# A change to a kernel

A Trainium2 kernel in Tile. Each change is traced through the code before it is run; then its result is given, and at the end why.

## The inputs

From the reference program:

~~~python
D_MODEL = 1024
BATCH = 1
SEQ = 2048
DEPTH = 1
CHUNK = 64
LRU_WIDTH = 512
LRU_HEADS = 8
LRU_HEAD_DIM = LRU_WIDTH // LRU_HEADS
LRU_CONV_WIDTH = 4
LRU_C = 8.0
GMLP_WIDTH = 512
GMLP_GROUPS = 4
GMLP_GROUP_DIM = GMLP_WIDTH // GMLP_GROUPS
GMLP_BLOCK = 128
MIX_WIDTH = LRU_WIDTH + GMLP_WIDTH
IN_COLS = 2 * LRU_WIDTH + 2 * GMLP_WIDTH
D_FF = 3 * D_MODEL
FFN_CONV_WIDTH = 3
N_MOD = 6
EPS = 1e-6
kernel_name = "hybrid_rglru_gmlp_convffn_block"
_first_inputs = setup_inputs
_narrow_inputs = setup_inputs
~~~

The reference program's inputs, by name, type and shape:

~~~text
x: float32 [1, 2048, 1024]
c: float32 [1, 1024]
w_ada: float32 [1, 1024, 6144]
b_ada: float32 [1, 6144]
g_mix_pre: float32 [1, 1024]
g_mix_post: float32 [1, 1024]
w_in: float32 [1, 1024, 2048]
conv_w: float32 [1, 4, 512]
conv_b: float32 [1, 512]
w_rgate: float32 [1, 8, 64, 64]
b_rgate: float32 [1, 8, 64]
w_igate: float32 [1, 8, 64, 64]
b_igate: float32 [1, 8, 64]
lru_a: float32 [1, 512]
v_norm_g: float32 [1, 512]
v_norm_b: float32 [1, 512]
w_spatial: float32 [1, 4, 128, 128]
b_spatial: float32 [1, 4, 128]
g_lru_out: float32 [1, 512]
g_gmlp_out: float32 [1, 512]
w_out: float32 [1, 1024, 1024]
g_ffn_pre: float32 [1, 1024]
g_ffn_post: float32 [1, 1024]
w_up: float32 [1, 1024, 6144]
ffn_conv_w: float32 [1, 3, 6144]
ffn_conv_b: float32 [1, 6144]
w_down: float32 [1, 3072, 1024]
~~~

## The kernel

This version passes the check below. Parts that the changes do not touch are left out, as marked.

~~~python
from contextlib import ExitStack
import numpy as np
import concourse.bass as bass
import concourse.tile as tile
from concourse import mybir
from concourse._compat import with_exitstack
from concourse.masks import make_identity
F32 = mybir.dt.float32
F32R = mybir.dt.float32r
AF = mybir.ActivationFunctionType
ALU = mybir.AluOpType
P = 128
D = 1024
SEQ = 2048
ND = D // P
TC = 512
NC = SEQ // TC
FT = 1024
NFC = SEQ // FT
NF = 24
GROUPS = [(0, 1), (1, 1), (2, 2), (4, 2), (6, 1), (7, 1)]
EPS = 1e-6
_COLS = [("c", 8), ("b_ada", 48), ("g_mix_pre", 8), ("g_mix_post", 8), ("conv_w", 16), ("conv_b", 4),
         ("b_rgate", 4), ("b_igate", 4), ("lru_a", 4), ("g_lru_out", 4), ("g_gmlp_out", 4),
         ("g_ffn_pre", 8), ("g_ffn_post", 8), ("ffn_conv_w", 144), ("ffn_conv_b", 48), ("v_norm_g", 4)]
_OFF = {}
# ... lines 27 to 30 left out
NCOL = _n
@with_exitstack
def block_kernel(ctx: ExitStack, tc: tile.TileContext, xt, cols, rows, wada, wada_r, win_k, win_s, win_v, wgate, wsp, wout, wup, wdown, out):
    nc = tc.nc
    const = ctx.enter_context(tc.tile_pool(name="const", bufs=1))
    tp = hp = ctx.enter_context(tc.tile_pool(name="tp", bufs=36))
    wp = ctx.enter_context(tc.tile_pool(name="wp", bufs=8))
    rw = ctx.enter_context(tc.tile_pool(name="rw", bufs=4))
    lp = ctx.enter_context(tc.tile_pool(name="lp", bufs=3))
    rp = ctx.enter_context(tc.tile_pool(name="rp", bufs=6))
    sp = ctx.enter_context(tc.tile_pool(name="sp", bufs=1))
    mixer_ps = ExitStack()
    ps = mixer_ps.enter_context(tc.tile_pool(name="ps", bufs=4, space=bass.MemoryType.PSUM))
    dram = ctx.enter_context(tc.tile_pool(name="dram", bufs=1, space=bass.MemoryType.DRAM))
    vec, act, pool, pe, sync = nc.vector, nc.scalar, nc.gpsimd, nc.tensor, nc.sync
    def t4(name):
        return tp.tile([P, 2, 512], F32, tag="t4", name=name)
    def y4(name):
        return tp.tile([P, 2, 512], F32R, tag="t4", name=name)
    def h4(name):
        return hp.tile([P, 2, 512], F32R, tag="t4", name=name)
    def psum(name):
        return ps.tile([P, 2, 512], F32, tag="ps", name=name)
    banks = []
    def bank(name):
        return banks[0].tile([P, 512], F32, tag="pf", name=name) if banks else psum(name)[:, 0]
    def bc2(ap):
        return ap.unsqueeze(1).broadcast_to([P, 2, 512])
    def ks(ts, k):
        return ts[k // 2][:, k % 2]
    bg = []
    def tick():
        for g in list(bg):
            try:
                next(g)
            except StopIteration:
                bg.remove(g)
    def drain(*gens):
        for g in gens or list(bg):
            for _ in g:
                pass
            if g in bg:
                bg.remove(g)
    def start(*gens):
        bg.extend(gens)
        return gens
    def wait(n):
        for _ in range(n):
            yield
    prm = const.tile([P, NCOL], F32, name="prm")
    sync.dma_start(out=prm, in_=cols)
    def col(name, j=0):
        o = _OFF[name] + j
        return prm[:, o:o + 1]
    def colr(name, j, n):
        o = _OFF[name] + j
        return prm[:, o:o + n]
    onesf = tp.tile([P, P], F32, tag="t4", name="onesf")
    vec.memset(onesf, 1.0 / D)
    onesD = const.tile([P, P], F32R, name="onesD")
    vec.tensor_copy(out=onesD, in_=onesf)
    ident = const.tile([P, P], F32, name="ident")
    make_identity(nc, ident)
    one = const.tile([P, 1], F32, name="one")
    vec.memset(one, 1.0)
    epst = const.tile([P, 1], F32, name="epst")
    vec.memset(epst, EPS)
    mhalf = const.tile([P, 4], F32, name="mhalf")
    pool.memset(mhalf, -0.5)
    x2d = dram.tile([NFC, P, ND, FT], F32, name="x2d")
    gd = dram.tile([NFC, P, NF, FT], F32, name="gd")
    o2d = dram.tile([2, P, 4, 2, 512], F32, name="o2d")
    def split(hi, lo, src, eng, leng=None):
        if eng == "act":
            act.copy(out=hi, in_=src)
        elif eng == "pool":
            pool.tensor_scalar(out=hi, in0=src, scalar1=1.0, scalar2=0.0, op0=ALU.mult, op1=ALU.add)
        else:
            vec.tensor_copy(out=hi, in_=src)
        (leng or vec).tensor_tensor(out=lo, in0=src, in1=hi.bitcast(F32), op=ALU.subtract)
    def weight(src, shape, name, eng="act", leng=None, mk=None, ahead=200, mkraw=None):
        with tc.high_priority(offset=ahead):
            raw = mkraw(f"{name}_r") if mkraw else rw.tile(shape, F32, tag="wraw", name=f"{name}_r")
            sync.dma_start(out=raw, in_=src)
            if mk is None:
                hi = wp.tile(shape, F32R, tag="w", name=f"{name}_h")
                lo = wp.tile(shape, F32R, tag="w", name=f"{name}_l")
            else:
                hi, lo = mk(shape, f"{name}_h"), mk(shape, f"{name}_l")
            split(hi, lo, raw, eng, leng)
        return hi, lo
    kept = {}
    def weight_once(key, src, shape, name, leng):
        if key in kept:
            with tc.high_priority(offset=200):
                hi = wp.tile(shape, F32R, tag="w", name=f"{name}_h")
                lo = wp.tile(shape, F32R, tag="w", name=f"{name}_l")
# ... lines 128 to 131 left out
        kept[key] = [dram.tile(shape, F32, name=f"kept_{key[0]}{key[1]}_{q}") for q in range(2)]
# ... lines 133 to 135 left out
    def h_like(shape, name):
        return hp.tile(shape, F32R, tag="t4", name=name)
    def mm3(out, w, m, first, last):
        (wh, wl), (mh, ml) = w, m
        pe.matmul(out=out, lhsT=wh, rhs=mh, start=first, stop=False)
        pe.matmul(out=out, lhsT=wh, rhs=ml, start=False, stop=False)
        pe.matmul(out=out, lhsT=wl, rhs=mh, start=False, stop=last)
    def mm3x2(outs, w, ms, first, last):
        (wh, wl) = w
        for o, (mh, ml) in zip(outs, ms):
            pe.matmul(out=o, lhsT=wh, rhs=mh, start=first, stop=False)
            pe.matmul(out=o, lhsT=wh, rhs=ml, start=False, stop=False)
        for o, (mh, ml) in zip(outs, ms):
            pe.matmul(out=o, lhsT=wl, rhs=mh, start=False, stop=last)
    def rms_split(ssum, name, n=512):
        with tc.high_priority(offset=100):
            shl = y4(f"{name}_hl")
            split(shl[:, 0, :n], shl[:, 1, :n], ssum, "dve")
        return shl
    def rms_bcast(shl, scale, name, tag="r2", bufs=2, n=512):
        pt = bank(f"{name}_m")
        for q in range(2):
            pe.matmul(out=pt[:, :n], lhsT=onesD, rhs=shl[:, q, :n], start=(q == 0), stop=(q == 1))
        r = rp.tile([P, 512], F32, tag="r", name=f"{name}_r")
        with tc.high_priority(offset=100):
            act.activation(out=r[:, :n], in_=pt[:, :n], func=AF.Sqrt, scale=scale, bias=epst)
            vec.reciprocal(out=r[:, :n], in_=r[:, :n])
        return r
    class SumSq:
        def __init__(self, name, eng=None):
            self.acc, self.name, self.n, self.eng = None, name, 0, eng or pool
        def add(self, t):
            s = t4(f"{self.name}_s{self.n}")
            self.n += 1
            act.activation(out=s, in_=t, func=AF.Square)
            if self.acc is None:
                self.acc = s
            else:
                self.eng.tensor_tensor(out=self.acc, in0=self.acc, in1=s, op=ALU.add)
        def done(self):
            a = self.acc
            vec.tensor_tensor(out=a[:, 0], in0=a[:, 0], in1=a[:, 1], op=ALU.add)
            return rms_split(a[:, 0], self.name)
    def load_x(src, c, j, name, mk=None):
        x = mk(f"{name}_{j}") if mk else lp.tile([P, 2, 512], F32, tag="ld", name=f"{name}_{j}")
        sync.dma_start(out=x, in_=src[c // 2, :, 2 * j:2 * j + 2, (c % 2) * 512:(c % 2) * 512 + 512])
        return x
    rx = {}
    h = {}
    def x_rms(c, late=2):
        q = SumSq(f"n{c}")
        for j in range(4):
            q.add(load_x(xt, c, j, f"xq{c}"))
            yield
        yield
        hl = q.done()
        yield from wait(late)
        rx[c] = rms_bcast(hl, 1.0, f"n{c}", "rr", 4)
    def build_h(src, c, hl, s, sh, name):
        hi, lo = hl
        r = rx[c]
        for j in range(4):
            x = load_x(src, c, j, name)
            hi.append(h4(f"{name}hi{j}"))
            lo.append(h4(f"{name}lo{j}"))
            for b in range(2):
                d = 2 * j + b
                vec.scalar_tensor_tensor(out=x[:, b], in0=x[:, b], scalar=s[:, d:d + 1], in1=r, op0=ALU.mult, op1=ALU.mult)
                act.activation(out=hi[j][:, b], in_=x[:, b], func=AF.Identity, bias=sh[:, d:d + 1])
            for b in range(2):
                d = 2 * j + b
                vec.scalar_tensor_tensor(out=lo[j][:, b], in0=x[:, b], scalar=sh[:, d:d + 1], in1=hi[j][:, b].bitcast(F32), op0=ALU.add, op1=ALU.subtract)
            yield
    cact = const.tile([P, 8], F32, name="cact")
    act.activation(out=cact, in_=colr("c", 0, 8), func=AF.Silu)
    modc = const.tile([P, 48], F32, name="modc")
    modv = modc.rearrange("p (m k) -> p m k", k=8)
    bav = colr("b_ada", 0, 48).rearrange("p (m k) -> p m k", k=8)
    def ada_task(m, pause=0):
        acc = tp.tile([P, 8, P], F32, tag="t4", name=f"ada_m{m}")
        flat = acc.rearrange("p k c -> p (k c)")
        for kt in range(8):
            w = lp.tile([P, 8 * P], F32, tag="ld", name=f"wada_{m}_{kt}")
            sync.dma_start(out=w, in_=wada_r[m - 2, kt])
            if kt == 0:
                vec.tensor_scalar(out=flat, in0=w, scalar1=cact[:, 0:1], scalar2=None, op0=ALU.mult)
            else:
                vec.scalar_tensor_tensor(out=flat, in0=w, scalar=cact[:, kt:kt + 1], in1=flat, op0=ALU.mult, op1=ALU.add)
            yield from wait(1 + pause)
        yield from wait(5)
        o = modv[:, m]
        for q in range(2):
            pt = bank(f"adaps_m{m}_{q}").rearrange("p (b c) -> p b c", c=P)
            for kb in range(4):
                pe.transpose(out=pt[:, kb], in_=acc[:, 4 * q + kb], identity=ident)
            vec.tensor_reduce(out=o[:, 4 * q:4 * q + 4], in_=pt, axis=mybir.AxisListType.X, op=ALU.add)
        vec.tensor_tensor(out=o, in0=o, in1=bav[:, m], op=ALU.add)
    sm = const.tile([P, 8], F32, name="sm")
    shm = modc[:, 0:8]
    gm = const.tile([P, 8], F32, name="gm")
    sf = const.tile([P, 8], F32, name="sf")
    shf = modc[:, 24:32]
    gf = const.tile([P, 8], F32, name="gf")
    tails = const.tile([P, NC, 4, 3], F32, name="tails")
    hlast = const.tile([P, NC, 4], F32, name="hlast")
    m8sp = const.tile([P, 4], F32, name="m8sp")
    p4sp = const.tile([P, 4], F32, name="p4sp")
    def softplus():
        la = colr("lru_a", 0, 4)
        e1, e2, e3, e4, spl = [const.tile([P, 4], F32, name=f"spt{i}") for i in range(5)]
        vec.scalar_tensor_tensor(out=e1, in0=la, scalar=-1.0, in1=la, op0=ALU.mult, op1=ALU.max)
        act.activation(out=e2, in_=e1, func=AF.Exp, scale=-1.0)
        vec.tensor_scalar(out=e3, in0=e2, scalar1=2.0, scalar2=None, op0=ALU.add)
        vec.reciprocal(out=e3, in_=e3)
        vec.tensor_tensor(out=e2, in0=e2, in1=e3, op=ALU.mult)
        vec.tensor_tensor(out=e3, in0=e2, in1=e2, op=ALU.mult)
        nt = 9
        vec.tensor_scalar(out=e4, in0=e3, scalar1=1.0 / (2 * nt + 1), scalar2=1.0 / (2 * nt - 1), op0=ALU.mult, op1=ALU.add)
        for n in range(nt - 2, -1, -1):
            vec.tensor_tensor(out=e4, in0=e4, in1=e3, op=ALU.mult)
            vec.tensor_scalar(out=e4, in0=e4, scalar1=1.0 / (2 * n + 1), scalar2=None, op0=ALU.add)
        vec.tensor_tensor(out=e4, in0=e4, in1=e2, op=ALU.mult)
        vec.tensor_scalar(out=e1, in0=la, scalar1=-1.0, scalar2=0.0, op0=ALU.mult, op1=ALU.max)
        vec.scalar_tensor_tensor(out=spl, in0=e4, scalar=2.0, in1=e1, op0=ALU.mult, op1=ALU.add)
        vec.tensor_scalar(out=m8sp, in0=spl, scalar1=-8.0, scalar2=None, op0=ALU.mult)
        vec.tensor_scalar(out=p4sp, in0=spl, scalar1=4.0, scalar2=None, op0=ALU.mult)
    cm = {}
    def mixer_consts():
        graw = lp.tile([P, 8, P], F32, tag="ld", name="graw")
        sync.dma_start(out=graw, in_=wgate)
        ghi = tp.tile([P, 8, P], F32R, tag="t4", name="ghi")
        glo = tp.tile([P, 8, P], F32R, tag="t4", name="glo")
        split(ghi, glo, graw, "pool")
        vb = lp.tile([P, 2, 512], F32, tag="ld", name="vb")
        sync.dma_start(out=vb, in_=rows.partition_broadcast(P))
        bw = t4("bw")
        sync.dma_start(out=bw[:, 1], in_=wsp)
        wsT = bw[:, 1].rearrange("p (g i) -> p g i", i=P)
        vec.memset(wsT[64:P, :, 0:64], 0.0)
        pt = psum("bsp")
        for g in range(4):
            pe.matmul(out=pt[:, 0, g * P:(g + 1) * P], lhsT=vb[:, 0, g * P:(g + 1) * P], rhs=wsT[:, g], start=True, stop=True)
        vec.tensor_tensor(out=bw[:, 0], in0=pt[:, 0], in1=vb[:, 1], op=ALU.add)
        cm.update(ghi=ghi, glo=glo, bsp=bw[:, 0], wsT=wsT)
    Y, HU = {}, {}
    last = {}
    def zmm(c, out, w, k):
        hi, lo = h[c]
        mm3(out, (w[0][:, k], w[1][:, k]), (ks(hi, k), ks(lo, k)), k == 0, k == 7)
    def zblock(c, b, out):
        w = weight_once(("s", b), win_s[b], [P, 8, P], f"win{c}_{b}", pool if b % 2 else vec)
        for k in range(8):
            zmm(c, out, w, k)
    def lru_conv(c, blk, pb, ab):
        w = [col("conv_w", t * 4 + blk) for t in range(4)]
        act.activation(out=ab, in_=pb, func=AF.Identity, scale=w[3], bias=col("conv_b", blk))
        for t, s in ((2, 1), (1, 2), (0, 3)):
            vec.scalar_tensor_tensor(out=ab[:, s:], in0=pb[:, :512 - s], scalar=w[t], in1=ab[:, s:], op0=ALU.mult, op1=ALU.add)
        if c < NC - 1:
            vec.tensor_copy(out=tails[:, c, blk], in_=pb[:, 509:512])
        if c > 0:
            tl = tails[:, c - 1, blk]
            for t, s in ((2, 1), (1, 2), (0, 3)):
                vec.scalar_tensor_tensor(out=ab[:, :s], in0=tl[:, 3 - s:], scalar=w[t], in1=ab[:, :s], op0=ALU.mult, op1=ALU.add)
# ... lines 300 to 313 left out
    def lru_scan(c):
        H = HU[c][0]
# ... lines 316 to 335 left out
    def lru_gate_out(c, j, pt):
        g = t4(f"gg{c}_{j}")
        last["gelu"] = act.activation(out=g, in_=pt, func=AF.Gelu_apprx_tanh)
        return g
    def v_proj(c):
# ... lines 341 to 354 left out
        V = []
# ... lines 356 to 360 left out
    def v_norm(c, V):
        st = sp.tile([P, 4, 6], F32, tag="bst", name=f"bst{c}")
        ag = sp.tile([P, 4, 2], F32, tag="bag", name=f"bag{c}")
        rv = sp.tile([P, 4], F32, tag="rv", name=f"rv{c}")
# ... lines 365 to 367 left out
        vec.tensor_scalar(out=rv, in0=ag[:, :, 1], scalar1=EPS, scalar2=None, op0=ALU.add)
        pool.tensor_tensor(out=rv, in0=rv, in1=mhalf, op=ALU.pow)
        nm = sp.tile([P, 4], F32, tag="nm", name=f"nm{c}")
        vec.scalar_tensor_tensor(out=nm, in0=ag[:, :, 0], scalar=-1.0, in1=rv, op0=ALU.mult, op1=ALU.mult)
# ... lines 372 to 389 left out
    def mixer_z(c, first=None):
        gates = []
        if first is None:
            A = []
            for j in range(2):
                pt = psum(f"lx{c}_{j}")
                a = t4(f"xc{c}_{j}")
                for b in range(2):
                    zblock(c, 2 * j + b, pt[:, b])
                    if b:
                        for e in range(2):
                            lru_conv(c, 2 * j + e, pt[:, e], a[:, e])
                    tick()
                A.append(a)
                gates.append(lru_gates(c, j, a))
                next(gates[j])
            G = []
        else:
            A, G = first
            for j in range(2):
                gates.append(lru_gates(c, j, A[j]))
                next(gates[j])
        V = v_proj(c)
        for j in range(len(G), 2):
            pt = psum(f"lg{c}_{j}")
            for b in range(2):
                zblock(c, 4 + 2 * j + b, pt[:, b])
                tick()
            G.append(lru_gate_out(c, j, pt))
        for g in gates:
            for _ in g:
                pass
        with tc.issue_after(last["gate"].ins):
            v_norm(c, V)
        lru_scan(c)
        U = HU[c][1]
        for j in range(2):
            pool.tensor_tensor(out=HU[c][0][j], in0=HU[c][0][j], in1=G[j], op=ALU.mult)
        for j in range(2):
            pt = psum(f"u{c}_{j}")
            for b in range(2):
                zblock(c, 8 + 2 * j + b, pt[:, b])
                tick()
            u = t4(f"uu{c}_{j}")
            act.activation(out=u, in_=pt, func=AF.Gelu_apprx_tanh)
            U.append(u)
        spatial(c, V, U)
    def norm_scale(c, late=2):
        qs = []
        for tiles, name in zip(HU[c], (f"rl{c}", f"rg{c}")):
            qs.append(SumSq(name))
            for t in tiles:
                qs[-1].add(t)
            yield
        hls = [q.done() for q in qs]
        yield from wait(late)
        rs = [rms_bcast(hl, 2.0, f"r{n}{c}") for n, hl in zip("lg", hls)]
        yield
        for tiles, gname, r in zip(HU[c], ("g_lru_out", "g_gmlp_out"), rs):
            for j in range(2):
# ... lines 450 to 452 left out
                yield
    def norm_split(c):
        Y[c] = []
        mk = y4 if c == NC - 1 else h4
        for tiles, name in zip(HU[c], (f"rl{c}", f"rg{c}")):
            for j in range(2):
                yt = mk(f"{name}h{j}"), mk(f"{name}l{j}")
                split(yt[0], yt[1], tiles[j], "act")
                Y[c].append(yt)
                yield
    def mixer_norm(c, late=2):
        yield from norm_scale(c, late)
        yield from norm_split(c)
    def mixer_out(c, late=False):
        Yt = Y[c]
        O = []
        q = SumSq(f"rp{c}")
        for j in range(4):
            pt = psum(f"o{c}_{j}")
            for b in range(2):
                wh, wl = weight_once(("o", 2 * j + b), wout[2 * j + b], [P, 8, P], f"wout{c}_{j}_{b}", pool if b else vec)
                for k in range(8):
                    mm3(pt[:, b], (wh[:, k], wl[:, k]), (Yt[k // 2][0][:, k % 2], Yt[k // 2][1][:, k % 2]), k == 0, k == 7)
                tick()
            o = t4(f"oo{c}_{j}")
            act.copy(out=o, in_=pt)
            q.add(o)
            if late:
                sync.dma_start(out=o2d[c - 2, :, j], in_=o)
            else:
                O.append(o)
        return O, q
    rlate = {}
    def late_rms(c, q):
        hl = q.done()
        yield
        rlate[c] = rms_bcast(hl, 1.0, f"rp{c}")
    def late_post(c):
        r = rlate[c]
        q = SumSq(f"rq{c}")
        for j in range(4):
            x = load_x(xt, c, j, f"xr{c}")
            o = t4(f"ol{c}_{j}")
            sync.dma_start(out=o, in_=o2d[c - 2, :, j])
            for b in range(2):
                vec.scalar_tensor_tensor(out=o[:, b], in0=o[:, b], scalar=gm[:, 2 * j + b:2 * j + b + 1], in1=r, op0=ALU.mult, op1=ALU.mult)
            vec.tensor_tensor(out=o, in0=o, in1=x, op=ALU.add)
            sync.dma_start(out=x2d[c // 2, :, 2 * j:2 * j + 2, (c % 2) * 512:(c % 2) * 512 + 512], in_=o)
            q.add(o)
            yield
        hl = q.done()
        yield
        rq[c] = hl
    rq = {}
    def mixer_post(c, O, q):
        yield
        hl = q.done()
        yield from wait(2)
        r = rms_bcast(hl, 1.0, f"rp{c}")
        q = SumSq(f"rq{c}")
        for j in range(4):
            x = load_x(xt, c, j, f"xr{c}")
            for b in range(2):
                o = O[j][:, b]
                vec.scalar_tensor_tensor(out=o, in0=o, scalar=gm[:, 2 * j + b:2 * j + b + 1], in1=r, op0=ALU.mult, op1=ALU.mult)
            pool.tensor_tensor(out=O[j], in0=O[j], in1=x, op=ALU.add)
            sync.dma_start(out=x2d[c // 2, :, 2 * j:2 * j + 2, (c % 2) * 512:(c % 2) * 512 + 512], in_=O[j])
            q.add(O[j])
            yield
        yield
        hl = q.done()
        yield from wait(6)
        rx[c] = rms_bcast(hl, 1.0, f"rq{c}", "rr", 4)
    def h_task(c, rms=True):
        if rms:
            yield from x_rms(c)
            yield
        h[c] = ([], [])
        yield from build_h(xt, c, h[c], sm, shm, f"x{c}")
    wk, adat, acc0, adap = {}, {}, {}, {}
    def first_ada(kb, n):
        adat[kb] = []
        o = sum(2 * m for k, m in GROUPS if k < kb)
        for q in range(2 * n):
            t = t4(f"ada{kb}_{q}")
            sync.dma_start(out=t, in_=wada[o + q].rearrange("p (a c) -> p a c", a=2))
            t = t.rearrange("p a c -> p (a c)").rearrange("p (t c) -> p t c", c=256 * n)
            adat[kb] += [t[:, i] for i in range(4 // n)]
    def first_acc(kb, n, kts):
        for kt in kts:
            w = adat[kb][kt]
            if kb not in acc0:
                acc0[kb] = t4(f"acc0_{kb}")[:, 0, :256 * n]
                vec.tensor_scalar(out=acc0[kb], in0=w, scalar1=cact[:, kt:kt + 1], scalar2=None, op0=ALU.mult)
            else:
                vec.scalar_tensor_tensor(out=acc0[kb], in0=w, scalar=cact[:, kt:kt + 1], in1=acc0[kb], op0=ALU.mult, op1=ALU.add)
    def first_pe(kb, kts):
        adap[kb] = psum(f"adap{kb}")
        for kt in kts:
            for m in range(2):
                pe.matmul(out=adap[kb][:, m, 0:1], lhsT=adat[kb][kt][:, m * P:(m + 1) * P], rhs=cact[:, kt:kt + 1], start=(kt == kts[0]), stop=False)
        for m in range(2):
            pe.matmul(out=adap[kb][:, m, 0:1], lhsT=acc0[kb][:, m * P:(m + 1) * P], rhs=one, start=False, stop=True)
    def first_tr(kb, n):
        adap[kb] = psum(f"adap{kb}")
        for i in range(2 * n):
            last["tr"] = pe.transpose(out=adap[kb][:, 0, i * P:(i + 1) * P], in_=acc0[kb][:, i * P:(i + 1) * P], identity=ident)
    def first_mod(kb, n, half):
        o, bias = modv[:, 0:2, kb:kb + n], bav[:, 0:2, kb:kb + n]
        if half:
            vec.tensor_tensor(out=o, in0=adap[kb][:, :, 0:1], in1=bias, op=ALU.add)
        else:
            vec.tensor_reduce(out=o, in_=adap[kb][:, 0, 0:256 * n].rearrange("p (m k c) -> p m k c", k=n, c=P), axis=mybir.AxisListType.X, op=ALU.add)
            vec.tensor_tensor(out=o, in0=o, in1=bias, op=ALU.add)
        vec.scalar_tensor_tensor(out=sm[:, kb:kb + n], in0=modc[:, 8 + kb:8 + kb + n], scalar=1.0, in1=colr("g_mix_pre", kb, n), op0=ALU.add, op1=ALU.mult)
    def first_w(kb):
        raw = t4(f"wk{kb}_r").rearrange("p a c -> p (a c)")[:, :6 * P].rearrange("p (b c) -> p b c", c=P)
        sync.dma_start(out=raw, in_=win_k[kb])
        wk[kb] = [raw]
    def first_wsplit(kb):
        w = [wp.tile([P, 8, P], F32R, tag="w", name=f"wk{kb}_{t}")[:, :6] for t in ("whi", "wlo")]
        split(*w, wk[kb][0], "act", pool)
        wk[kb] = w
    def first_xr(kb, eng):
        x = ks(x0, kb)
        eng.tensor_tensor(out=x, in0=x, in1=rx[0], op=ALU.mult)
    def first_h(kb):
        if kb % 2 == 0:
            hi.append(h4(f"x0hi{kb}"))
            lo.append(h4(f"x0lo{kb}"))
        x = ks(x0, kb)
        act.activation(out=x, in_=x, func=AF.Identity, scale=sm[:, kb:kb + 1], bias=shm[:, kb:kb + 1])
        act.copy(out=ks(hi, kb), in_=x)
    def first_lo(kb):
        vec.tensor_tensor(out=ks(lo, kb), in0=ks(x0, kb), in1=ks(hi, kb).bitcast(F32), op=ALU.subtract)
    def first_z(kb, bs):
        for b in bs:
            w = wk[kb]
            mm3(fp[b // 2][:, b % 2], (w[0][:, b], w[1][:, b]), (ks(hi, kb), ks(lo, kb)), kb == 0, kb == 7)
    def first_z_after(kb):
        with tc.issue_after(last["tr"].ins):
            first_z(kb, range(6))
    def ahead(f, *a):
        with tc.high_priority(offset=40):
            f(*a)
# ... lines 598 to 608 left out
    for j, x in enumerate(x0):
        sq.append(hp.tile([P, 2, 512], F32, tag="t4", name=f"n0_s{j}"))
        act.activation(out=sq[j], in_=x, func=AF.Square)
    vec.tensor_tensor(out=sq[1], in0=sq[1], in1=sq[0], op=ALU.add)
    vec.tensor_tensor(out=sq[1], in0=sq[1], in1=sq[2], op=ALU.add)
    vec.tensor_tensor(out=sq[3][:, 0], in0=sq[3][:, 0], in1=sq[3][:, 1], op=ALU.add)
# ... lines 615 to 617 left out
    rx[0] = rp.tile([P, 512], F32, tag="r", name="n0_r")
    act.activation(out=rx[0], in_=n0[:, 0], func=AF.Sqrt, scale=1.0, bias=epst)
    vec.reciprocal(out=rx[0], in_=rx[0])
# ... lines 621 to 646 left out
    ahead(first_tr, 2, 2)
    ahead(first_mod, 2, 2, False)
    first_z_after(1)
    ahead(first_wsplit, 2)
# ... lines 651 to 655 left out
    first_z(2, range(6))
    ahead(first_xr, 4, pool)
    ahead(first_xr, 5, pool)
    ahead(first_lo, 3)
    ahead(first_acc, 4, 2, range(2, 8))
    ahead(first_tr, 4, 2)
    ahead(first_mod, 4, 2, False)
    first_z_after(3)
    ahead(first_wsplit, 4)
# ... lines 665 to 669 left out
    first_z(4, range(6))
    ahead(first_xr, 6, pool)
    ahead(first_xr, 7, pool)
    ahead(first_lo, 5)
    ahead(first_acc, 6, 1, range(3, 8))
    ahead(first_tr, 6, 1)
    ahead(first_mod, 6, 1, False)
    first_z_after(5)
    ahead(first_wsplit, 6)
# ... lines 679 to 682 left out
    ahead(first_tr, 7, 1)
    ahead(first_mod, 7, 1, False)
    first_z_after(6)
    ahead(first_wsplit, 7)
# ... lines 687 to 692 left out
    for j in range(2):
        a = t4(f"xc0_{j}")
        for b in range(2):
            lru_conv(0, 2 * j + b, fp[j][:, b], a[:, b])
        A0.append(a)
    G0 = [lru_gate_out(0, 0, fp[2])]
    ht = start(h_task(1))
    for _ in range(2):
        tick()
    m2, = start(ada_task(2, 2))
    mixer_z(0, (A0, G0))
    drain(*ht)
    for c in range(1, NC):
        nt = start(mixer_norm(0) if c == 1 else norm_split(c - 1))
        xr = start(x_rms(c + 1, 8)) if c + 1 < NC else ()
        mixer_z(c)
        drain(*xr, *nt)
        if c == 1:
            m3, = start(ada_task(3, 1))
        if c == 2:
            m4, = start(ada_task(4, 1))
        if c + 1 < NC:
            ht = start(h_task(c + 1, False), norm_scale(c, 3))
            O, q = mixer_out(c - 1)
            drain(*ht)
            if c == 1:
                drain(m2)
                vec.tensor_tensor(out=gm, in0=modc[:, 16:24], in1=colr("g_mix_post", 0, 8), op=ALU.mult)
            start(mixer_post(c - 1, O, q))
    drain()
    vec.scalar_tensor_tensor(out=sf, in0=modc[:, 32:40], scalar=1.0, in1=colr("g_ffn_pre", 0, 8), op0=ALU.add, op1=ALU.mult)
    H2 = {}
    PLAIN = 2
    hs = dram.tile([NFC, 2, 4, P, 2, 512], F32, name="hs")
    wkd = dram.tile([NF, 7, P, 2, 4, P], F32, name="wkd")
    def put(C, i, o, x):
        hl = h4(f"h{o}_{C}{i}h"), h4(f"h{o}_{C}{i}l")
        split(hl[0], hl[1], x, "act")
        H2.setdefault(C, {}).setdefault(o, [None, None])[i] = hl
    def normed(C, t, j, name):
        x = load_x(x2d, 2 * C + t, j, name)
        for b in range(2):
            d = 2 * j + b
            vec.scalar_tensor_tensor(out=x[:, b], in0=x[:, b], scalar=sf[:, d:d + 1], in1=rx[2 * C + t], op0=ALU.mult, op1=ALU.mult)
            act.activation(out=x[:, b], in_=x[:, b], func=AF.Identity, bias=shf[:, d:d + 1])
        return x
    def h2_plain(C, i):
        for q, (o, t, j) in enumerate((("11", 0, i), ("12", 0, i + 2), ("21", 1, i), ("22", 1, i + 2))):
            x = normed(C, t, j, f"xf{C}{i}{o}")
            put(C, i, o, x)
            act.dma_start(out=hs[C, i, q], in_=x)
            yield
    def h2_sums(C, i, get, plain=()):
        a21 = get(1, i, "21")
        a22 = get(1, i + 2, "22")
        if plain:
            put(C, i, "22", a22)
        yield
        vec.tensor_tensor(out=a22, in0=a22, in1=a21, op=ALU.add)
        put(C, i, "s1", a22)
        yield
        a11 = get(0, i, "11")
        if plain:
            put(C, i, "11", a11)
        yield
        vec.tensor_tensor(out=a22, in0=a22, in1=a11, op=ALU.subtract)
        put(C, i, "s2", a22)
        yield
        vec.tensor_tensor(out=a11, in0=a11, in1=a21, op=ALU.subtract)
        put(C, i, "s3", a11)
        yield
        a12 = get(0, i + 2, "12")
        if plain:
            put(C, i, "12", a12)
        yield
        vec.tensor_tensor(out=a12, in0=a12, in1=a22, op=ALU.subtract)
        put(C, i, "s4", a12)
    def from_store(C, i):
        def get(t, j, o):
            x = lp.tile([P, 2, 512], F32, tag="ld", name=f"hs{C}{i}{o}")
            sync.dma_start(out=x, in_=hs[C, i, ("11", "12", "21", "22").index(o)])
            return x
        return get
    def from_x2(C, i):
        return lambda t, j, o: normed(C, t, j, f"xf{C}{i}{o}")
    ftails = const.tile([P, 2 * NF, 2], F32, name="ftails")
    def f_tile(name):
        return tp.tile([P, FT], F32, tag="t4", name=name)
    def e_tile(name):
        return rp.tile([P, 512], F32, tag="r", name=name)
    def piece(src, name):
        t = wp.tile([P, 2, 4, P], F32R, tag="w", name=name)
        split(t[:, 0], t[:, 1], src, "act")
        return t
    def conv(C, blk, R):
        a = f_tile(f"a{C}_{blk}")
        w = [col("ffn_conv_w", t * 48 + blk) for t in range(3)]
        act.activation(out=a, in_=R, func=AF.Identity, scale=w[2], bias=col("ffn_conv_b", blk))
        for t, s in ((1, 1), (0, 2)):
            vec.scalar_tensor_tensor(out=a[:, s:], in0=R[:, :FT - s], scalar=w[t], in1=a[:, s:], op0=ALU.mult, op1=ALU.add)
        if C == 0:
            act.copy(out=ftails[:, blk], in_=R[:, FT - 2:FT])
        else:
            for t, s in ((1, 1), (0, 2)):
                vec.scalar_tensor_tensor(out=a[:, :s], in0=ftails[:, blk, 2 - s:], scalar=w[t], in1=a[:, :s], op0=ALU.mult, op1=ALU.add)
        return a
    def raw_up(C, f):
        wg, wv = [rw.tile([P, 8, P], F32, tag="wraw", name=f"wu{q}{C}_{f}") for q in "gv"]
        sync.dma_start(out=wg, in_=wup[f])
        sync.dma_start(out=wv, in_=wup[NF + f])
        return wg[:, :4], wg[:, 4:], wv[:, :4], wv[:, 4:]
    PIECES = ("11", "t1", "t2", "21", "22", "t3", "t4")
    def up_weights(C, f):
        n = f"{C}_{f}"
        w = {}
        if C == 1 and f >= PLAIN:
            with tc.high_priority(offset=200):
                for q, k in enumerate(PIECES):
                    if q % 3 == 2:
                        w[k] = rw.tile([P, 2, 4, P], F32R, tag="wraw", name=f"wr{k}_{n}")
                    else:
                        w[k] = wp.tile([P, 2, 4, P], F32R, tag="w", name=f"w{k}_{n}")
                    sync.dma_start(out=w[k].bitcast(F32), in_=wkd[f, q])
            return w
        with tc.high_priority(offset=200):
            b11, b21, b12, b22 = raw_up(C, f)
            t = lp.tile([P, 2, 4, P], F32, tag="ld", name=f"wt{n}")
            t2, t1 = t[:, 0], t[:, 1]
            w["11"] = piece(b11, f"w11_{n}")
            pool.tensor_tensor(out=t1, in0=b12, in1=b11, op=ALU.subtract)
            w["t1"] = piece(t1, f"wt1_{n}")
            pool.tensor_tensor(out=t2, in0=b22, in1=t1, op=ALU.subtract)
            w["t2"] = piece(t2, f"wt2_{n}")
            w["21"] = piece(b21, f"w21_{n}")
            pool.tensor_tensor(out=b12, in0=b22, in1=b12, op=ALU.subtract)
            w["22"] = piece(b22, f"w22_{n}")
            w["t3"] = piece(b12, f"wt3_{n}")
            pool.tensor_tensor(out=t2, in0=b21, in1=t2, op=ALU.subtract)
            w["t4"] = piece(t2, f"wt4_{n}")
        if C == 0:
            for q, k in enumerate(PIECES):
                sync.dma_start(out=wkd[f, q], in_=w[k].bitcast(F32))
        return w
    def prod(C, pt, a, w, first=True, last=True, more=False):
        for k in range(4):
            hi, lo = H2[C][a][k // 2]
            wh, wl, mh, ml = w[:, 0, k], w[:, 1, k], hi[:, k % 2], lo[:, k % 2]
            pe.matmul(out=pt, lhsT=wh, rhs=mh, start=first and not more and k == 0, stop=False, skip_group_check=more)
            pe.matmul(out=pt, lhsT=wh, rhs=ml, start=False, stop=False, skip_group_check=more)
            pe.matmul(out=pt, lhsT=wl, rhs=mh, start=False, stop=last and k == 3, skip_group_check=more)
    def gated(C, f, v, g):
        act.activation(out=g, in_=g, func=AF.Gelu_apprx_tanh)
        vec.tensor_tensor(out=g, in0=g, in1=v, op=ALU.mult)
        sync.dma_start(out=gd[C, :, f], in_=g)
    def up_plain(C, f):
        n = f"{C}_{f}"
        with tc.high_priority(offset=200):
            b11, b21, b12, b22 = raw_up(C, f)
            w = {k: piece(b, f"w{k}_{n}") for k, b in (("12", b12), ("22", b22), ("11", b11), ("21", b21))}
        R = []
        for c in "21":
            r = f_tile(f"R{c}{n}")
            for t in range(2):
                pt = bank(f"up{c}{t}{n}")
                prod(C, pt, f"{t + 1}1", w["1" + c], last=False)
                prod(C, pt, f"{t + 1}2", w["2" + c], first=False)
                act.copy(out=r[:, 512 * t:512 * t + 512], in_=pt)
            R.append(conv(C, NF * (c == "2") + f, r))
            tick()
        gated(C, f, *R)
    def up_pair(C, f):
        n = f"{C}_{f}"
        w = up_weights(C, f)
        pa = bank(f"upa{n}")
        prod(C, pa, "11", w["11"])
        m1 = e_tile(f"m1{n}")
        act.copy(out=m1, in_=pa)
        pc = bank(f"upc{n}")
        prod(C, pc, "s1", w["t1"])
        m5 = e_tile(f"m5{n}")
        act.copy(out=m5, in_=pc)
        yield
        prod(C, pa, "s2", w["t2"], more=True)
        x0 = e_tile(f"x0{n}")
        act.copy(out=x0, in_=pa)
        Rg, Rv = f_tile(f"Rg{n}"), f_tile(f"Rv{n}")
        pb = bank(f"upb{n}")
        prod(C, pb, "12", w["21"])
        vec.tensor_tensor(out=Rg[:, :512], in0=pb, in1=m1, op=ALU.add)
        prod(C, pc, "s4", w["22"], more=True)
        vec.tensor_tensor(out=Rv[:, :512], in0=pc, in1=x0, op=ALU.add)
        prod(C, pa, "s3", w["t3"], more=True)
        vec.tensor_tensor(out=Rv[:, 512:], in0=pa, in1=m5, op=ALU.add)
        v = conv(C, NF + f, Rv)
        yield
        prod(C, pa, "22", w["t4"], more=True)
        act.copy(out=Rg[:, 512:], in_=pa)
        g = conv(C, f, Rg)
        gated(C, f, v, g)
    def up_phase(C, f0, on=lambda f: None):
        before = None
        for f in range(f0, NF):
            on(f)
            g = up_pair(C, f)
            next(g)
            if before:
                drain(before)
            next(g)
            before = g
            tick()
        drain(before)
    done = []
    def down(C, t):
        n = f"{C}{t}"
        sl = slice(512 * t, 512 * t + 512)
        pts = {}
        G, W = {}, {}
        def operands(f):
            if f % 2 == 0:
                with tc.high_priority(offset=150):
                    raw = rw.tile([P, 2, 512], F32, tag="wraw", name=f"gr{n}_{f}")
                    sync.dma_start(out=raw, in_=gd[C, :, f:f + 2, sl])
                    hl = [wp.tile([P, 2, 512], F32R, tag="w", name=f"g{q}{n}_{f}") for q in "hl"]
                    split(hl[0], hl[1], raw, "act")
                for b in range(2):
                    G[f + b] = hl[0][:, b], hl[1][:, b]
            W[f] = weight(wdown[f], [P, 8, P], f"wd{n}_{f}", ahead=150)
        def mm(f, d):
            if d not in pts:
                pts[d] = bank(f"dn{n}_{d}")
            wh, wl = W[f]
            mm3(pts[d], (wh[:, d], wl[:, d]), G[f], f == 0, f == NF - 1)
        O, acc = [], []
        end = C == NFC - 1 and t == 1
        def evict(d):
            if d % 2 == 0:
                O.append(t4(f"fo{n}_{d}"))
            acc.append(e_tile(f"fs{n}_{d}"))
            act.activation(out=acc[-1], in_=pts[d], func=AF.Square)
            o = O[-1][:, d % 2]
            if end and d % 2:
                vec.tensor_copy(out=o, in_=pts[d])
            else:
                act.copy(out=o, in_=pts[d])
            if d:
                vec.tensor_tensor(out=acc[0], in0=acc[0], in1=acc[-1], op=ALU.add)
        for f in range(2):
            operands(f)
            for d in range(7):
                mm(f, d)
            tick()
        while done:
            drain(done.pop(0))
        for f in range(2):
            mm(f, 7)
        for f in range(2, NF - 2):
            operands(f)
            for d in range(8):
                mm(f, d)
            tick()
        for f in range(NF - 2, NF):
            operands(f)
        for d in range(8):
            for f in range(NF - 2, NF):
                mm(f, d)
            evict(d)
            tick()
        hl = rms_split(acc[0], f"fr{n}")
        if end:
            copied = sync.dma_start(out=out[C, :, :, sl], in_=x2d[C, :, :, sl])
        def final():
            r = rms_bcast(hl, 1.0, f"fr{n}")
            yield
            for j in range(4):
                if not end:
                    xr = lp.tile([P, 2, 512], F32, tag="ld", name=f"fx{n}_{j}")
                    sync.dma_start(out=xr, in_=x2d[C, :, 2 * j:2 * j + 2, sl])
                for b in range(2):
                    o = O[j][:, b]
                    vec.scalar_tensor_tensor(out=o, in0=o, scalar=gf[:, 2 * j + b:2 * j + b + 1], in1=r, op0=ALU.mult, op1=ALU.mult)
                if end:
                    add = pool.dma_start(out=out[C, :, 2 * j:2 * j + 2, sl], in_=O[j], accum_op=ALU.add)
                    tc.add_manual_dep(add.ins, copied.ins.name, mybir.DependencyInfo(mybir.DependencyClass.Sync, mybir.DependencyReason.DATA), reason="residual in place")
                    continue
                vec.tensor_tensor(out=O[j], in0=O[j], in1=xr, op=ALU.add)
                sync.dma_start(out=out[C, :, 2 * j:2 * j + 2, sl], in_=O[j])
                yield
        done.append(final())
    def late_chunks():
        yield from late_rms(NC - 1, q3)
        for c in (NC - 2, NC - 1):
            yield
            yield from late_post(c)
            yield
            rx[c] = rms_bcast(rq[c], 1.0, f"rq{c}")
    nt = start(mixer_norm(NC - 1, 2))
    for _ in range(2):
        tick()
    nt += start(h2_plain(0, 0))
    O, q = mixer_out(NC - 2, True)
    drain(*nt)
    lt = start(late_rms(NC - 2, q))
    nt = start(h2_plain(0, 1), h2_sums(0, 0, from_store(0, 0)))
    O, q3 = mixer_out(NC - 1, True)
    drain(*lt, *nt)
    mixer_ps.close()
    banks.append(ctx.enter_context(tc.tile_pool(name="pf", bufs=8, space=bass.MemoryType.PSUM)))
    st = start(h2_sums(0, 1, from_store(0, 1)))
    for f in range(PLAIN):
        for _ in range(2):
            tick()
        up_plain(0, f)
    drain(*st)
    up_phase(0, PLAIN, lambda f: start(late_chunks()) if f == PLAIN + 1 else None)
    drain()
    for t in range(2):
        start(h2_sums(1, t, from_x2(1, t), True), *(() if t else (ada_task(5, 1),)))
        down(0, t)
        drain()
        if t == 0:
            vec.tensor_tensor(out=gf, in0=modc[:, 40:48], in1=colr("g_ffn_post", 0, 8), op=ALU.mult)
    up_phase(1, 0, lambda f: [drain(done.pop(0)) for _ in done[:]] if f == 1 else None)
    for t in range(2):
        down(1, t)
    for g in done:
        drain(g)
_OUTS = [((NFC, P, ND, FT), "float32")]
def _layout(i):
    a = {k: np.asarray(v) for k, v in i.items()}
    x = a["x"][0]
    r = {}
    r["xt"] = x.reshape(NFC, FT, ND, P).transpose(0, 3, 2, 1)
    def cc(v):
        return np.asarray(v).reshape(-1, P).T
    parts = {"c": a["c"][0]}
    for k, _ in _COLS[1:]:
        parts[k] = a[k][0].reshape(-1)
    r["cols"] = np.concatenate([cc(parts[k]) for k, _ in _COLS], axis=1)
    r["rows"] = np.stack([a["v_norm_b"][0], a["b_spatial"][0].reshape(-1)], axis=0)
    w = a["w_ada"][0].reshape(8, P, 6, 8, P)
    first = []
    for kb, n in GROUPS:
        t = w[:, :, 0:2, kb:kb + n].transpose(1, 0, 2, 3, 4).reshape(P, 2 * n, 1024)
        first += [t[:, q] for q in range(2 * n)]
    first = np.stack(first, axis=0)
    rest = w[:, :, 2:].reshape(8, P, 4, D).transpose(2, 0, 1, 3)
    r["wada"] = first
# ... lines 1040 to 1044 left out
    g = np.zeros((2, 4, 2, 64, 2, 64), np.float32)
    for q, k in enumerate(("w_rgate", "w_igate")):
        wg = a[k][0].reshape(4, 2, 64, 64)
        for s in range(2):
# ... lines 1049 to 1052 left out
    r["wup"] = a["w_up"][0].reshape(8, P, 48, P).transpose(2, 1, 0, 3)
    r["wdown"] = a["w_down"][0].reshape(NF, P, ND, P)
    return {k: np.ascontiguousarray(v) for k, v in r.items()}
_ARGS = ["xt", "cols", "rows", "wada", "wada_r", "win_k", "win_s", "win_v", "wgate", "wsp", "wout", "wup", "wdown"]
def kernel(**inputs):
    import concourse.bacc as _bacc
    import concourse.tile as _tile
    from concourse import mybir as _mybir
    from concourse.bass_utils import run_bass_kernel_spmd as _run
    nc = _bacc.Bacc("TRN2", target_bir_lowering=False, num_devices=1, dynamic_dma_scratch_size=2048)
    lay = _layout(inputs)
    arrays, args = {}, []
    for name in _ARGS:
        a = lay[name]
        arrays[f"in_{name}_dram"] = a
        args.append(nc.dram_tensor(f"in_{name}_dram", a.shape, _mybir.dt.from_np(a.dtype), kind="ExternalInput").ap())
    for i, (shape, dtype) in enumerate(_OUTS):
        dt = _mybir.dt.from_np(np.dtype(dtype))
        args.append(nc.dram_tensor(f"out_{i}_dram", shape, dt, kind="ExternalOutput").ap())
    with _tile.TileContext(nc, schedule_with_timeline_sim=True) as tc:
        block_kernel(tc, *args)
    r = _run(nc, [arrays], core_ids=[0])
# ... lines 1075 to 1077 left out
~~~

## The check

Each version is built for the chip and then run in the instruction-level simulator with its race detector on. The run must end, and the outputs must be finite and agree with the reference within bounds. A version can fail by a data race, a semaphore race, a deadlock, NaN or inf, wrong values, a read of memory that it has not written, or a refusal by the build. The simulator fills memory that was never written with NaN and refuses most reads of bytes that still belong to an earlier tile. Tile gives a tile its slot at its first write; tiles of one tag take their slots in the order in which the code first writes them, while other ready work may be reordered; a deadlock over slots is found when the kernel is built.

## Change 1, to the kernel above

~~~diff
--- before.py
+++ after.py
@@ -224,11 +224,15 @@
             yield from wait(1 + pause)
         yield from wait(5)
         o = modv[:, m]
-        for q in range(2):
-            pt = bank(f"adaps_m{m}_{q}").rearrange("p (b c) -> p b c", c=P)
-            for kb in range(4):
-                pe.transpose(out=pt[:, kb], in_=acc[:, 4 * q + kb], identity=ident)
-            vec.tensor_reduce(out=o[:, 4 * q:4 * q + 4], in_=pt, axis=mybir.AxisListType.X, op=ALU.add)
+        if banks:
+            pts = [bank(f"adaps_m{m}_{q}").rearrange("p (b c) -> p b c", c=P) for q in range(2)]
+        else:
+            pts = [psum(f"adaps_m{m}").rearrange("p q (b c) -> p (q b) c", c=P)]
+        n = 8 // len(pts)
+        for kb in range(8):
+            pe.transpose(out=pts[kb // n][:, kb % n], in_=acc[:, kb], identity=ident)
+        for q, pt in enumerate(pts):
+            vec.tensor_reduce(out=o[:, n * q:n * q + n], in_=pt, axis=mybir.AxisListType.X, op=ALU.add)
         vec.tensor_tensor(out=o, in0=o, in1=bav[:, m], op=ALU.add)
     sm = const.tile([P, 8], F32, name="sm")
     shm = modc[:, 0:8]
@@ -475,7 +479,8 @@
                     mm3(pt[:, b], (wh[:, k], wl[:, k]), (Yt[k // 2][0][:, k % 2], Yt[k // 2][1][:, k % 2]), k == 0, k == 7)
                 tick()
             o = t4(f"oo{c}_{j}")
-            act.copy(out=o, in_=pt)
+            with tc.high_priority(offset=60 if late else 0):
+                act.copy(out=o, in_=pt)
             q.add(o)
             if late:
                 sync.dma_start(out=o2d[c - 2, :, j], in_=o)
@@ -703,7 +708,7 @@
     mixer_z(0, (A0, G0))
     drain(*ht)
     for c in range(1, NC):
-        nt = start(mixer_norm(0) if c == 1 else norm_split(c - 1))
+        nt = start(mixer_norm(0, 4) if c == 1 else norm_split(c - 1))
         xr = start(x_rms(c + 1, 8)) if c + 1 < NC else ()
         mixer_z(c)
         drain(*xr, *nt)
@@ -747,29 +752,33 @@
         a22 = get(1, i + 2, "22")
         if plain:
             put(C, i, "22", a22)
+        else:
+            a11 = get(0, i, "11")
+            a12 = get(0, i + 2, "12", True)
         yield
         vec.tensor_tensor(out=a22, in0=a22, in1=a21, op=ALU.add)
         put(C, i, "s1", a22)
         yield
-        a11 = get(0, i, "11")
         if plain:
+            a11 = get(0, i, "11")
             put(C, i, "11", a11)
-        yield
+            yield
         vec.tensor_tensor(out=a22, in0=a22, in1=a11, op=ALU.subtract)
         put(C, i, "s2", a22)
         yield
         vec.tensor_tensor(out=a11, in0=a11, in1=a21, op=ALU.subtract)
         put(C, i, "s3", a11)
         yield
-        a12 = get(0, i + 2, "12")
         if plain:
+            a12 = get(0, i + 2, "12")
             put(C, i, "12", a12)
-        yield
+            yield
         vec.tensor_tensor(out=a12, in0=a12, in1=a22, op=ALU.subtract)
         put(C, i, "s4", a12)
     def from_store(C, i):
-        def get(t, j, o):
-            x = lp.tile([P, 2, 512], F32, tag="ld", name=f"hs{C}{i}{o}")
+        def get(t, j, o, other=False):
+            n = f"hs{C}{i}{o}"
+            x = rw.tile([P, 2, 512], F32, tag="wraw", name=n) if other else lp.tile([P, 2, 512], F32, tag="ld", name=n)
             sync.dma_start(out=x, in_=hs[C, i, ("11", "12", "21", "22").index(o)])
             return x
         return get
@@ -902,28 +911,34 @@
             tick()
         drain(before)
     done = []
+    od = dram.tile([P, ND, 512], F32, name="od")
     def down(C, t):
         n = f"{C}{t}"
         sl = slice(512 * t, 512 * t + 512)
         pts = {}
         G, W = {}, {}
+        end = C == NFC - 1 and t == 1
+        by_dram = C == 0 and t == 1
+        last_f = 4 if end else 2
         def operands(f):
             if f % 2 == 0:
                 with tc.high_priority(offset=150):
                     raw = rw.tile([P, 2, 512], F32, tag="wraw", name=f"gr{n}_{f}")
                     sync.dma_start(out=raw, in_=gd[C, :, f:f + 2, sl])
-                    hl = [wp.tile([P, 2, 512], F32R, tag="w", name=f"g{q}{n}_{f}") for q in "hl"]
+                    if f >= NF - last_f and end:
+                        hl = [h4(f"g{q}{n}_{f}") for q in "hl"]
+                    else:
+                        hl = [wp.tile([P, 2, 512], F32R, tag="w", name=f"g{q}{n}_{f}") for q in "hl"]
                     split(hl[0], hl[1], raw, "act")
                 for b in range(2):
                     G[f + b] = hl[0][:, b], hl[1][:, b]
-            W[f] = weight(wdown[f], [P, 8, P], f"wd{n}_{f}", ahead=150)
+            W[f] = weight(wdown[f], [P, 8, P], f"wd{n}_{f}", ahead=150, mk=h_like if f >= NF - last_f and end else None)
         def mm(f, d):
             if d not in pts:
                 pts[d] = bank(f"dn{n}_{d}")
             wh, wl = W[f]
             mm3(pts[d], (wh[:, d], wl[:, d]), G[f], f == 0, f == NF - 1)
         O, acc = [], []
-        end = C == NFC - 1 and t == 1
         def evict(d):
             if d % 2 == 0:
                 O.append(t4(f"fo{n}_{d}"))
@@ -936,6 +951,8 @@
                 act.copy(out=o, in_=pts[d])
             if d:
                 vec.tensor_tensor(out=acc[0], in0=acc[0], in1=acc[-1], op=ALU.add)
+            if by_dram and d % 2:
+                sync.dma_start(out=od[:, d - 1:d + 1], in_=O[-1])
         for f in range(2):
             operands(f)
             for d in range(7):
@@ -945,32 +962,41 @@
             drain(done.pop(0))
         for f in range(2):
             mm(f, 7)
-        for f in range(2, NF - 2):
+        for f in range(2, NF - last_f):
             operands(f)
             for d in range(8):
                 mm(f, d)
             tick()
-        for f in range(NF - 2, NF):
+        for f in range(NF - last_f, NF):
             operands(f)
         for d in range(8):
-            for f in range(NF - 2, NF):
+            for f in range(NF - last_f, NF):
                 mm(f, d)
             evict(d)
             tick()
         hl = rms_split(acc[0], f"fr{n}")
         if end:
-            copied = sync.dma_start(out=out[C, :, :, sl], in_=x2d[C, :, :, sl])
+            copied = sync.dma_start(out=out[C, :, :4, sl], in_=x2d[C, :, :4, sl])
+            X = []
+            for j in range(2):
+                X.append(t4(f"fx{n}_{j}"))
+                sync.dma_start(out=X[j], in_=x2d[C, :, 4 + 2 * j:6 + 2 * j, sl])
         def final():
             r = rms_bcast(hl, 1.0, f"fr{n}")
             yield
             for j in range(4):
-                if not end:
+                if by_dram:
+                    O[j] = t4(f"fo{n}_{j}")
+                    sync.dma_start(out=O[j], in_=od[:, 2 * j:2 * j + 2])
+                if end and j > 1:
+                    xr = X[j - 2]
+                elif not end:
                     xr = lp.tile([P, 2, 512], F32, tag="ld", name=f"fx{n}_{j}")
                     sync.dma_start(out=xr, in_=x2d[C, :, 2 * j:2 * j + 2, sl])
                 for b in range(2):
                     o = O[j][:, b]
                     vec.scalar_tensor_tensor(out=o, in0=o, scalar=gf[:, 2 * j + b:2 * j + b + 1], in1=r, op0=ALU.mult, op1=ALU.mult)
-                if end:
+                if end and j < 2:
                     add = pool.dma_start(out=out[C, :, 2 * j:2 * j + 2, sl], in_=O[j], accum_op=ALU.add)
                     tc.add_manual_dep(add.ins, copied.ins.name, mybir.DependencyInfo(mybir.DependencyClass.Sync, mybir.DependencyReason.DATA), reason="residual in place")
                     continue
@@ -1011,7 +1037,8 @@
         drain()
         if t == 0:
             vec.tensor_tensor(out=gf, in0=modc[:, 40:48], in1=colr("g_ffn_post", 0, 8), op=ALU.mult)
-    up_phase(1, 0, lambda f: [drain(done.pop(0)) for _ in done[:]] if f == 1 else None)
+    up_phase(1, 0, lambda f: start(done.pop(0)) if f == 3 else None)
+    drain()
     for t in range(2):
         down(1, t)
     for g in done:
~~~

### Trace

1. The hunks, in order.
 - `ada_task`: all eight transposes precede the reductions, in one two-bank `ps` tile, or in two one-bank `pf` tiles once `banks` is filled.
 - `mixer_out`: the copy `o <- pt` gets priority offset 60 when `late`, else 0.
 - Main loop: `mixer_norm(0, 4)` in place of `mixer_norm(0)`.
 - `h2_sums` and `from_store`: without `plain`, `a11` (tag `ld`) and `a12` (now tag `wraw` of `rw`) are loaded in the first step, and two yields go.
 - `down`: new DRAM tile `od`; `end` moves up; `by_dram` for C=0, t=1; `last_f` is 4 at the end; late operands move to tag `t4`.
 - `evict` stores pairs to `od`. `final` reloads them.
 - End residual: half by accumulate, half through tiles `X`.
 - `up_phase(1, 0, ...)`: the old `final` is started at f=3 and ticked, with a `drain()` after.

2. `ada_task` before the banks exist: `psum(...)` is [P, 2, 512]. The view `p q (b c) -> p (q b) c` has strides 512 and 128, which merge to eight blocks of 128. With `n = 8`, block kb is written by transpose kb, four per 2 KiB bank, and one `tensor_reduce` reads [P, 8, 128] into `o[:, 0:8]`. VectorE takes a single PSUM input there. Transposes overwrite and accumulate nothing, so bit clearing within a bank does no harm. This closes.

3. With `banks`, only `ada_task(5, 1)` runs, in `down(0, 0)`. Each kt costs two yields, so 16, then `wait(5)` makes 21, and the transposes come on tick 22. Ticks: two for f=0,1 and twenty for f=2..21, so tick 22 falls after f=21, when all eight `pf` banks are accumulators. Can two more tiles get slots? The remaining products `mm(22, d)`, `mm(23, d)` write tiles that already hold slots, so they may be moved ahead. `evict(0)` frees the first bank and `evict(1)` the second. `evict` asks for no `pf` tile, and its `t4` and `r` tiles do not follow the `adaps` tiles in any tag. This closes.

4. `mixer_out` and `mixer_norm(0, 4)`: the first alters priority only, and the data dependence of `o` on `pt` stays. The second adds two yields, and `drain(*xr, *nt)` still finishes it before `norm_split` results are used in `mixer_out`. The body of `norm_scale` is partly left out, but its printed `yield from wait(late)` takes the number.

5. `h2_sums`, arguments: `get(0, i + 2, "12", True)` is called only without `plain`. `from_store` takes four arguments. The lambda of `from_x2` takes three and is used only with `plain` True. No argument mismatch.

6. `h2_sums`, slots. The first use is `nt = start(h2_plain(0, 1), h2_sums(0, 0, from_store(0, 0)))`, ticked inside `mixer_out(NC - 1, True)`. `tick` goes through `list(bg)` in order: `late_rms`, `h2_plain`, `h2_sums`. Tag `ld` has `bufs=3`.
 - Tick 1: `h2_plain` loads x(11) in `ld` and puts it in two `t4` tiles. `h2_sums` loads a21, a22 and, new here, a11 in `ld`, and a12 in `wraw`.
 - x(11) is freed after its `put` and its store to `hs`, so a11 gets that slot. The three `ld` slots then hold a21, a22, a11.
 - Tick 2: `h2_plain` loads x(12) in `ld`, then `put(C, i, "12", x)` first-writes two `t4` tiles. Only then does `h2_sums` add into a22 and run `put(C, i, "s1", a22)` with its two `t4` tiles.
 - Tick 3: the s2 subtraction and its put. Tick 4: the s3 subtraction and its put.

7. Question: what frees an `ld` slot for x(12)?
 - a21 is last read by `vec.tensor_tensor(out=a11, in0=a11, in1=a21, op=ALU.subtract)`, the s3 step.
 - a11 is released even later, after the put of s3. a22 is read until the s4 step.
 - So the s3 subtraction must run first. It overwrites a11, which the s2 step `out=a22, in0=a22, in1=a11` reads, so s2 precedes it.
 - s2 overwrites a22, which the two instructions of `put(..., "s1", a22)` read, so that put must come before.
 - That put writes `hs1_00h` and `hs1_00l`, tag `t4`. In code order they follow `h12_01h` and `h12_01l`, and tiles of one tag are first written in code order.
 - `h12_01h` is written by the split of x(12), which needs x(12) loaded.
 The chain returns to its start: x(12), a21's slot, s3, s2, put s1, the `t4` order, put 12, x(12). Free `t4` slots do not help, as the link is order and not space.

8. Would the same reasoning condemn the version before? There a11 was loaded on tick 3, after x(21), so x(12) and x(21) used the third slot in turn. On tick 4, x(22) met three held slots. But put s1 (tick 2) stood before put 22 in `t4` order, so s2's subtraction, then s3's, could be moved ahead, and a21 was freed before any `t4` tile after put 22 was needed. The old order has an exit; two fewer `h2_plain` loads before a11 remove it. Moving a12 to `wraw` frees nothing early, because the three held `ld` tiles are the others.

9. `by_dram`: `evict` writes `od[:, d - 1:d + 1]` at d=1,3,5,7 from the finished pair, so all eight columns are written. `final` reads `od[:, 2 * j:2 * j + 2]` for j=0..3 through the same DRAM tile, whose accesses are tracked. `O[j]` exists for all four j. This closes.

10. `up_phase(1, 0)`: at f=3 `done` holds the one `final` of (0, 1). Its `r` occupies one of six `rp` slots to f=7, and a pair needs m1, m5, x0, with m1 and m5 of the next pair begun after the older x0 is consumed. H2[1] holds 7·2·2 = 28 of 36 `t4` slots, leaving eight for R, conv and reloaded tiles. No cycle appears.

11. The end of `down(1, 1)`: `NF - 4 = 20`, so f=20..23 take 4 tiles of g and 8 of weights in `t4`, after H2[1] is dead. `copied` covers blocks 0..3 and the accumulating DMAs j=0,1 write exactly those, with the manual dependency kept. X holds blocks 4..5 and 6..7, read as `X[j - 2]` for j=2,3. The accumulates stay on GpSimd, which the Trainium skill requires of them. This closes.

12. Weighing: the rest closes, and step 7 is a cycle over `ld` slots and `t4` order that holds on every schedule with the stated slot rules. The forecast is that the build meets it while scheduling `mixer_out(NC - 1, True)` and reports a deadlock.

Verdict before the run: it deadlocks (chance of passing: 13 in 100).

### Result

The version deadlocked.

~~~text
DeadlockException: Deadlock detected!
Tile xf0112_3_4530 (needed by I-4531, InstDMACopy from kernel.py::181) is waiting for a slot of tag 'ld' of pool 'lp' (bufs=3); all of that tag's slots are held by hs0011_4492, hs0021_4488, hs0022_4490.
If the tiles on a line above must be live at the same time, raise bufs= for their tag or give some of them another tag.
  line 1099, in kernel: with _tile.TileContext(nc, schedule_with_timeline_sim=True) as tc:
~~~

## Trying a fix

Steps 6 and 7 of the trace already found this fault. `xf0112_3_4530` is x(12) of `h2_plain(0, 1)`; the holders `hs0021_4488`, `hs0022_4490` and `hs0011_4492` are a21, a22 and a11. The early a11 needs a slot outside tag `ld`; `wraw`, where a12 already goes, has one.

~~~diff
--- before.py
+++ after.py
@@ -754,5 +754,5 @@
             put(C, i, "22", a22)
         else:
-            a11 = get(0, i, "11")
+            a11 = get(0, i, "11", True)
             a12 = get(0, i + 2, "12", True)
         yield
~~~

Only a21 and a22 now stay in `ld`, so x(12), x(21) and x(22) rotate through the third slot, each freed after its put and store. The new load is on `wraw`: a11 and a12 take two of four slots, and in the second use `raw_up(0, 0)` takes the other two, while s4 is issued before `raw_up(0, 1)`. The `t4` count is unchanged and tight, near 35 of 36. Passing is likely. Chance of passing: 85 in 100.

The patched version passed the check.

The pass confirms that moving a11 to `wraw` breaks the cycle; both early loads stay. It removes the fault, which arises when the kernel is built; the patched version was not run on a chip. The price is a second of the four `wraw` slots while `h2_sums` runs, which `raw_up` also uses. No run tested a hunk of the change alone, and the forecast's `t4` count of 35 was not measured.

## Why change 1 failed

The deciding rule is that tiles of one tag are first written in code order. It comes from the statement of the check; the message gives only the waiting tile and the holders.

On a chip. The build stops while the instructions are being ordered, so no program exists and nothing reaches a chip.

The trace in hindsight. Steps 6 and 7 decided it, and step 8 holds too: one `h2_plain` load now precedes a11 instead of three. A slip without weight: step 5 says "`from_store` takes four arguments"; `from_store(C, i)` takes two, and the `get` it returns takes four. Step 4 rested partly on the left-out body of `norm_scale`. The failing build stopped while ordering the instructions, so that run did not settle the steps on `ada_task`, `down` and `up_phase`. The patched version keeps those hunks and passed, which bears out their conclusion that they close, though not each count on the way.

To carry over. When a load into a small tag is moved earlier in a generator that is ticked alongside another user of that tag, list the holders after each tick and follow what frees the first of them, including the first-write order of any second tag that both generators write.
